# A change to a kernel

A Trainium2 kernel in Tile. Each change is traced through the code before it is run; then its result is given, and at the end why.

## The inputs

From the reference program:

~~~python
D_MODEL = 1024
BATCH = 1
SEQ = 128
DEPTH = 2
DEC_BATCH = 1
DEC_SEQ = 512
PAST_LEN = 128
GRID_W = 64
DIFF_HEADS = 4
DIFF_DH = 64
RET_HEADS = 4
RET_DK = 64
RET_DV = 128
RET_CHUNK = 128
MLA_HEADS = 4
MLA_Q_LORA = 384
MLA_KV_LORA = 256
MLA_NOPE = 128
MLA_ROPE = 64
MLA_V = 128
N_BRANCH = 3
BRANCH_W = 512
D_FF = 4 * D_MODEL
Q_BLOCK = 128
ROT_DIM = 64
ROPE_BASE = 10000.0
EPS = 1e-6
SPLIT_SIZES = (
    DIFF_HEADS * 2 * DIFF_DH,
    DIFF_HEADS * 2 * DIFF_DH,
    DIFF_HEADS * 2 * DIFF_DH,
    RET_HEADS * RET_DK,
    RET_HEADS * RET_DK,
    RET_HEADS * RET_DV,
    RET_HEADS * RET_DV,
    MLA_Q_LORA,
    MLA_KV_LORA,
    MLA_ROPE,
    N_BRANCH * D_MODEL,
)
D_IN = sum(SPLIT_SIZES)
kernel_name = "hybrid_diffretmla_diffusion_step"
F32 = jnp.float32
_first_inputs = setup_inputs
_narrow_inputs = setup_inputs
~~~

The reference program's inputs, by name, type and shape:

~~~text
x_prompt: float32 [1, 128, 1024]
x_sample: float32 [1, 512, 1024]
cache_diff_k: float32 [1, 2, 128, 8, 64]
cache_diff_v: float32 [1, 2, 128, 4, 128]
cache_mla_ckv: float32 [1, 2, 128, 256]
cache_mla_krope: float32 [1, 2, 128, 64]
state_ret: float32 [1, 2, 2, 4, 64, 128]
c: float32 [1, 1024]
c_ctx: float32 [1024]
w_mod: float32 [2, 1024, 6144]
b_mod: float32 [2, 6144]
norm1: float32 [2, 1024]
norm2: float32 [2, 1024]
w_in: float32 [2, 1024, 6848]
diff_qn: float32 [2, 64]
diff_kn: float32 [2, 64]
diff_lambda: float32 [2, 4, 64]
diff_subln: float32 [2, 128]
ret_decay: float32 [2, 2, 4]
ret_gn: float32 [2, 128]
mla_qa_norm: float32 [2, 384]
w_mla_qb: float32 [2, 384, 768]
mla_kva_norm: float32 [2, 256]
w_mla_kvb: float32 [2, 256, 1024]
mla_qn: float32 [2, 192]
mla_kn: float32 [2, 192]
w_branch: float32 [2, 3, 512, 1024]
w_out: float32 [2, 1024, 1024]
w_up: float32 [2, 1024, 4096]
w_down: float32 [2, 4096, 1024]
~~~

## The kernel

This version passes the check below. Parts that the changes do not touch are left out, as marked.

~~~python
from contextlib import ExitStack
import math
import concourse.bass as bass
import concourse.tile as tile
from concourse import mybir
from concourse._compat import with_exitstack
F32 = mybir.dt.float32
F32R = mybir.dt.float32r
AF = mybir.ActivationFunctionType
ALU = mybir.AluOpType
AX = mybir.AxisListType
PSUM = bass.MemoryType.PSUM
# ... lines 13 to 16 left out
T = 640
# ... lines 18 to 23 left out
@with_exitstack
def body(ctx, tc, ins, outs):
    nc = tc.nc
    DEPTH = ins["w_in"].shape[0]
    MUL, ADD, SUB = ALU.mult, ALU.add, ALU.subtract
    const = ctx.enter_context(tc.tile_pool(name="const", bufs=1))
# ... lines 30 to 37 stand in the diff
    cnt = [0]
    eng = dict(pe=0.0, a=0.0, v=0.0, p=0.0, sp=0.0, dma=0.0)
    LAT = dict(pe=0.2, a=0.146, v=0.114, p=0.12, dma=0.0)
    info = {}
    rel = {k: [0.0] * n for k, n in BUFS.items()}
    fin = [0.0]
# ... lines 44 to 95 left out
    def slot(t, cost):
        for a, b in held:
            if b <= t:
                continue
            if t + cost <= a:
                break
            t = b
        return t
    def begin(e, cost, reads, writes, fast):
        t = max(eng[e], after(e, reads, writes))
        return slot(t, cost) if shares(e, reads, writes, fast) else t
    slow = [27.0, 0.0]
    def est(e, cost, reads, writes, fast=False):
        t = begin(e, cost, reads, writes, fast)
        if shares(e, reads, writes, fast):
            held.append((t, t + cost))
# ... lines 112 to 122 left out
    def dma(out, in_, q="sp"):
        n = 4
        for s in out.shape:
            n *= s
        c = {"sp": 0.5, "p": 1.04, "a": 0.5}[q]
        t0 = max(eng[q], after("dma", [in_], [out]))
        eng[q] = t0 + c
        if n < 65536:
            e = max([e for t, e in sent[-48:] if t <= t0] + [t0 + 1.1]) + n / 360e3
        else:
            e = eng["dma"] = max(eng["dma"], t0 + 1.1) + n / 360e3
            sent.append((t0, e))
        note("dma", e + 0.9, [in_], [out])
        {"sp": nc.sync, "p": nc.gpsimd, "a": nc.scalar}[q].dma_start(out=out, in_=in_)
# ... lines 137 to 139 left out
    def get(tag, shape, dt=F32):
        avail[tag] -= 1
        assert avail[tag] >= 0, tag
        t = alloc(ps if tag in PS else sb, shape, dt, tag, BUFS[tag])
        owner[t.name] = tag
        rel[tag].sort()
        info[t.name] = [rel[tag].pop(0), {}, {}, 0.0]
        return t
    def free(*ts_):
        for t in ts_:
            tag = owner.pop(t.name)
            avail[tag] += 1
            rel[tag].append(info.pop(t.name)[3])
# ... lines 153 to 157 left out
    def need(**kw):
        while not has(kw):
            yield "idle"
# ... lines 161 to 166 left out
    def written(*ts_):
        while any(w > eng["pe"] for t in ts_ for w, _ in info[t.name][1].values()):
            yield "idle"
    def s5(dt=F32R, shape=(128, 2, T)):
        return get("s5", shape, dt)
    class Keys:
# ... lines 173 to 175 left out
        def hl(self, c0, c1, p0=0, p1=128):
# ... lines 177 to 181 left out
        def slot(self, g, c0, c1):
            if c0 >= 640:
                t, c0, c1 = self.x, c0 - 640, c1 - 640
            else:
                t = self.m
            return t[64 * g:64 * g + 64, g, c0:c1], t[64 - 64 * g:128 - 64 * g, g, c0:c1], t[:, g, c0:c1]
        def free(self):
            free(self.m, self.x)
# ... lines 190 to 200 left out
        def free(self):
            free(*self.t)
            if self.x is not None:
                free(self.x)
# ... lines 205 to 245 left out
    def side(gen, first=False):
# ... lines 247 to 249 left out
        else:
            sides.append(s)
# ... lines 252 to 270 left out
    def mm(out, lhsT, rhs, start, stop, beside=False):
        n = rhs.free_size()
        kind = 2 if lhsT.dtype != F32R else int(lhsT.shape[0] == 64)
        cost = max(0.222, n / 600.0) if kind == 2 else max(0.108, n / 2400.0 + 0.0135) + TURN.get((turn[0], kind), 0.0)
        turn[0] = kind
        est("pe", 0.02 if beside else cost, [lhsT, rhs], [out])
        nc.tensor.matmul(out, lhsT, rhs, start=start, stop=stop)
    def mm3(out, a, b, start, stop):
        (ah, al), (bh, bl) = a, b
        mm(out, ah, bh, start, False)
        mm(out, ah, bl, False, False)
        mm(out, al, bh, False, stop)
# ... lines 283 to 303 left out
    def tt(out, in0, in1, op, engs="v"):
        n = out.free_size()
        costs = {"v": c_dve(n)}
        if "p" in engs and not inps(out, in0, in1):
            costs["p"] = 0.15 + 0.0021 * n
        e = choose(costs, [in0, in1], [out])
        est(e, costs[e], [in0, in1], [out])
        (nc.vector if e == "v" else nc.gpsimd).tensor_tensor(out=out, in0=in0, in1=in1, op=op)
# ... lines 312 to 317 left out
    def cp(out, in_, engs="va", scale=None):
        costs = {"v": c_dve(out.free_size(), not inps(in_)), "a": c_act(in_)}
        costs = {e: costs[e] for e in engs}
        e = choose(costs, [in_] + aps(scale), [out], True)
        est(e, costs[e] + 0.05 * bool(aps(scale)), [in_] + aps(scale), [out], True)
        if e == "a":
            nc.scalar.activation(out=out, in_=in_, func=AF.Copy, **({} if scale is None else {"scale": scale}))
        elif scale is None:
            nc.vector.tensor_copy(out, in_)
        else:
            nc.vector.tensor_scalar(out=out, in0=in_, scalar1=scale, scalar2=None, op0=ALU.mult)
    def split(src, h, lo):
        cp(h, src)
        tt(lo, src, h, SUB, "vp")
    def splits(src, h, lo):
        yield "a"
        cp(h, src)
        yield "v"
        tt(lo, src, h, SUB, "vp")
# ... lines 337 to 342 left out
    def square(out, in_):
        if choose({"a": c_act(in_), "v": c_dve(out.free_size())}, [in_], [out]) == "a" or inps(in_):
            act(out, in_, AF.Square)
        else:
            tt(out, in_, in_, MUL)
    def two(a):
        return a.rearrange("p (a b) -> p a b", a=2)
    ident = const.tile([128, 128], F32, name="ident")
    ones = const.tile([128, 128], F32R, name="ones")
# ... lines 352 to 358 stand in the diff
    epst = const.tile([128, 1], F32, name="epst")
    pc = const.tile([128, 58], F32, name="pc")
    bmod = const.tile([128, 96], F32, name="bmod")
    cT = const.tile([128, 8, 32], F32, name="cT")
    modT = const.tile([128, DEPTH, 48, 2], F32, name="modT")
    AB = const.tile([128, DEPTH, 2, 2, 8], F32, name="AB")
    lam = const.tile([128, 2], F32, name="lam")
    lg = const.tile([128, 2, 2, 4], F32, name="lg")
    lgp = const.tile([128, 2, 2, 2], F32, name="lgp")
    cX = const.tile([128, 8, 2], F32, name="cX")
    nlb = const.tile([128, 2, 4], F32, name="nlb")
    decc = const.tile([128, 2, 2, 4], F32, name="decc")
# ... lines 371 to 390 left out
    def add_chunk(src, kt, w, sels):
        nchunk[0] += 1
        for s in sels:
            units.append((nchunk[0] - 1, src, kt, w, s))
    SLOTS = ("R0", "R1", "Mk", "M", "Q0", "Q1", "D0q", "D0k", "D0", "D1q", "D1k", "D1")
    def gat(l, slot):
        return ([2, 2, 0, 0, 8, 0, 0, 2, 2, 0, 2, 6], [2, 2, 0, 0, 8, 0, 2, 2, 0, 0, 2, 6] or [2, 2, 0, 0, 8, 0, 0, 2, 2, 0, 2, 6])[l][SLOTS.index(slot)]
    def plan(l):
        wi = ins["w_in"][l].rearrange("(k p) n -> p k n", p=128)
        def fm(o, n, src=wi, kt=8, k0=0):
            w = 1024 // kt
            for i in range(0, n, w):
                m = min(w, n - i)
                add_chunk(src[:, k0:k0 + kt, o + i:o + i + m], kt, m,
# ... lines 405 to 408 left out
        qb = ins["w_mla_qb"][l].rearrange("(k p) n -> p k n", p=128)
        kvb = ins["w_mla_kvb"][l].rearrange("(k p) n -> p k n", p=128)
        wb = [ins["w_branch"][l, i].rearrange("(k p) n -> p k n", p=128) for i in range(3)]
# ... lines 412 to 422 left out
        def gates(n):
            for _ in range(n // 2):
# ... lines 425 to 436 left out
        for p in range(2):
            qkv(p)
            gates(gat(l, f"Q{p}"))
# ... lines 440 to 448 left out
        wo = ins["w_out"][l].rearrange("(k p) n -> p k n", p=128)
        fm(0, 1024, wo)
        wu = ins["w_up"][l].rearrange("(k p) n -> p k n", p=128)
        wd = ins["w_down"][l].rearrange("(k p) n -> p k n", p=128)
# ... lines 453 to 464 left out
    alts = {2: "pt"}
# ... lines 466 to 470 left out
    def loader():
        for k in range(nchunk[0]):
            yield from need(stg=1)
            _, src, kt, w, _ = first_unit[k]
            t = get("stg", [128, 1024])
            v = t[:, 0:kt * w].rearrange("p (k n) -> p k n", k=kt)
            if isinstance(src, list):
                for i, x in enumerate(src):
                    dma(v[:, :, 64 * i:64 * i + 64], x)
            else:
                dma(v, src)
            staged[k] = (t, v)
            yield "idle"
    def feeder():
        for i, (key, _, kt, w, sel) in enumerate(units):
# ... lines 486 to 536 left out
    def gemm_half(w, xh, xl, kt, evac, c0, c1, ready=None, every=3, box=None):
# ... lines 538 to 542 left out
        for k in range(kt):
            if ready is not None:
                yield from until(lambda: ready(k, c0 // 320))
            for i, (W, X) in enumerate(((wh, xh), (wh, xl), (wl, xh))):
                mm(g, W[:, k, :], X(k)[:, c0:c1], k == 0 and i == 0, k == kt - 1 and i == 2)
# ... lines 548 to 550 left out
        if box is not None and not box:
            yield from need(f=1)
            box.append(ft())
# ... lines 554 to 558 left out
        for c0, c1 in H2:
            yield from gemm_half(w, xh, xl, kt, evac, c0, c1, ready)
        wfree(w)
    def gemm_raw(xh, xl, kt, scale=None):
        w = yield from wget()
        box = []
        for c0, c1 in H2:
            yield from gemm_half(w, xh, xl, kt, lambda g, a, b: cp(box[0][:, a:b], g, scale=scale), c0, c1, box=box)
        wfree(w)
        return box[0]
    def gemm_first(xh, xl, kt, evacs, ready, step=8):
        ws_ = []
        for _ in evacs:
            ws_.append((yield from wget()))
        bs = {}
        for k0 in range(0, kt, step):
            for h, (c0, c1) in enumerate(H2):
                if h not in bs:
                    bs[h] = []
                    for _ in evacs:
                        yield from until(lambda: has({"g": 1}) or (step < kt and has({"tp": 1})))
                        bs[h].append(bank("g" if has({"g": 1}) else "tp"))
                for k in range(k0, k0 + step):
                    yield from until(lambda: ready(k, h))
                    for w, b in zip(ws_, bs[h]):
                        for i, (W, X) in enumerate(((w[0], xh), (w[0], xl), (w[1], xh))):
                            mm(b[:, 0:c1 - c0], W[:, k, :], X(k)[:, c0:c1], k == 0 and i == 0, k == kt - 1 and i == 2)
# ... lines 586 to 593 left out
    def to_raw(r, scale=None, engs="va"):
        def ev(g, c0, c1):
            cp(r[:, c0:c1], g, engs, scale)
        return ev
    def rstd(mat, a, y, n, d, parts=()):
# ... lines 599 to 603 left out
        yield from need(sc=1)
        b = bank("sc")
        for i in range(2):
            if not parts:
                mm(b[:, i, 0:hn], mat[:, :].bitcast(F32), a[:, i * hn:i * hn + hn], True, True)
            for c, m, h, lo in parts:
                c0, c1 = max(c, i * hn), min(c + m, i * hn + hn)
                if c0 < c1:
                    for j, x in enumerate((h, lo)):
                        mm(b[:, i, c0 - i * hn:c1 - i * hn], mat, x[:, c0 - c:c1 - c], j == 0, j == 1)
        pt = b[:, :, 0:hn]
        a, y = a[:, 0:n], y[:, 0:n]
        yield "a"
        act(two(y), pt, AF.Ln, scale=1.0 / d, bias=epst[:, 0:1])
# ... lines 618 to 620 left out
        stt(two(a), pt, d * EPS, two(a), ADD, MUL)
        free(b)
        stt(y, a, 3.0 * d, y, SUB, MUL)
        yield "v"
    def row_sums(p, a, mat, n):
        for t in range(5):
            mm(p[:, n * t:n * t + n], a[:, 128 * t:128 * t + 128], mat, t == 0, t == 4)
    def row_rstd(y, z, n, d, fac, s=None):
# ... lines 629 to 632 left out
        act(a, y, AF.Square)
        yield "v"
        stt(a, z, d * EPS, a, ADD, MUL)
        stt(y, a, 3.0 * d, y, SUB, MUL)
        if s is None:
            ts(y, y, FAC[d] * fac)
        else:
            stt(y, y, FAC[d] * fac, s, MUL, MUL)
    def split2(src, Q, ql):
        for g in range(2):
            r = slice(64 * g, 64 * g + 64)
            yield "a"
# ... lines 645 to 651 stand in the diff
            h, lo, _ = keys.slot(g, c0, c1)
            yield from splits(src[r], h, lo)
    def rope(x, t, n=NL):
        m = x.shape[0]
        est("v", c_dve(n), [x[:, 0:n]], [t[:, 0:n]])
        nc.vector.stream_shuffle(out=t[:, 0:n], in_=x[:, 0:n], mask=SWAP)
        yield "v"
        tt(x[:, 0:n], x[:, 0:n], ropeC[0:m, 0:n], MUL, "vp")
        tt(t[:, 0:n], t[:, 0:n], ropeS[0:m, 0:n], MUL, "vp")
        yield "v"
        tt(x[:, 0:n], x[:, 0:n], t[:, 0:n], ADD)
        yield "v"
    def conditioning(c_st):
# ... lines 665 to 674 left out
        stt(sg, p0[:, 0:16], 0.0, t1, ALU.min, SUB)
        act(sg, sg, AF.Exp)
        for i in range(2):
            tt(cT[:, :, i], sg[:, 8 * i:8 * i + 8], p0[:, 8 * i:8 * i + 8], MUL)
# ... lines 679 to 686 left out
    def params(brow, rows, rows2):
        yield from until(lambda: "x" in done)
        yield from written(brow, rows)
        yield from need(tp=1)
# ... lines 691 to 694 left out
        cp(bmod, p1[:, 0:96])
        cp(pc[:, 0:32], p1[:, 128:160])
        free(brow, rows, p1)
        done["p"] = 1
        yield from until(lambda: "m" in done)
# ... lines 700 to 706 stand in the diff
        p1 = bank("tp")
        tr(p1[:, 0:26], rows2[0:26, 0:128], 26)
        yield
        cp(pc[:, 32:58], p1[:, 0:26])
        free(rows2, p1)
# ... lines 712 to 717 left out
        yield from need(f=3)
        dl, pr, tmp = ft(), ft(), ft()
        rd, u, d2, s, s2, acc = (tmp[:, 16 * i:16 * i + 16] for i in range(6))
        dma(dl[:, 0:512], ins["diff_lambda"].rearrange("l a d -> (l a d)").partition_broadcast(128), "p")
        dma(rd, ins["ret_decay"].rearrange("l a h -> (l a h)").partition_broadcast(128), "p")
        yield 6.0
        dv = dl[:, 0:512].rearrange("p (l a b d) -> p l a b d", l=2, a=2, b=2)
        pv = pr[:, 0:256].rearrange("p (l a d) -> p l a d", l=2, a=2)
        for l in range(2):
            tt(pv[:, l], dv[:, l, :, 0, :], dv[:, l, :, 1, :], MUL)
# ... lines 728 to 733 left out
        for l in range(2):
            li = 0.8 - 0.6 * math.exp(-0.3 * l)
            stt(lam[:, l:l + 1], s4[:, 2 * l + 1:2 * l + 2], -li, s4[:, 2 * l:2 * l + 1], ADD, SUB)
# ... lines 737 to 742 left out
        tt(s, u, d2, MUL)
        tt(s2, s, s, MUL)
        nc.vector.memset(acc, 1.0 / 19.0)
        for n in (17, 15, 13, 11, 9, 7, 5, 3, 1):
            tt(acc, acc, s2, MUL)
            ts(acc, acc, 1.0 / n, op0=ADD)
        tt(acc, acc, s, MUL)
# ... lines 750 to 764 left out
    def mod_load(hf, k):
        t = s5(F32, (128, 1024))
        for i, c in ((0, 1024 + 512 * hf), (512, 512 * hf)):
            dma(t[:, i:i + 512], ins["w_mod"][0, 128 * k:128 * k + 128, c:c + 512])
        return t
    def mod_mm(pm, k, t):
        for qd in range(4):
            mm(pm[32 * qd:32 * qd + 32, 0:256], cT[:, k, :], t[:, 256 * qd:256 * qd + 256], k == 0, k == 7, qd > 0)
# ... lines 773 to 786 left out
    def mod_fin(hf, pm):
        yield from need(f=1)
        m = ft()
        cp(m[:, 0:256], pm[:, 0:256])
        free(pm)
        yield "v"
        yield from need(tp=1)
# ... lines 794 to 798 left out
        pv = p2[:, 0:256].rearrange("p (b w q c) -> p b w q c", b=2, w=2, q=2)
        for w in range(2):
# ... lines 801 to 803 left out
            for c in range(2):
                tt(ov[:, :, :, c], pv[:, :, w, :, c], bm, ADD)
            mod_scale(0, t0, 4)
        free(p2)
    def mods(l, a, b, gap, start=lambda: True):
# ... lines 809 to 812 left out
        while todo or q:
            if accs is None:
                yield from need(p=4 - len(q))
                accs = [get("p", [128, T]) for _ in range(2)]
            while todo and len(q) < 2 and has({"p": 1}):
                t0, n, k = todo.pop(0)
                w = get("p", [128, T])
                dma(w[:, 0:128 * n], ins["w_mod"][l, 128 * k:128 * k + 128, 128 * t0:128 * (t0 + n)])
                q.append((t0, n, k, w))
# ... lines 822 to 835 left out
            if k == 7:
# ... lines 837 to 859 left out
                pv = p2[:, 0:2 * n].rearrange("p (j c) -> p j c", c=2)
# ... lines 861 to 902 left out
    def norm(l, which):
        base = 0 if which == 0 else 24
        hs, ts_, ok, shared = [], {}, set(), {}
        def half(b):
# ... lines 907 to 914 left out
            pt = shared["b"][:, b, 0:320]
# ... lines 916 to 926 left out
            for j in range(8):
# ... lines 928 to 936 left out
                tt(t, xt(j)[:, c0:c1], y, MUL, "vp")
# ... lines 938 to 961 left out
    def hl(s, c0=0, c1=T, p0=0, p1=128):
# ... lines 963 to 976 left out
    def softmax_tile(parts, base, n, r):
        yield from need(sc=1, p=1)
        p = get("p", [128, T])
        sc = bank("sc")
        halves = [(b, c1 - c0, parts(base + c0, base + c1)) for b, (c0, c1) in enumerate(H2 if n == T else ((0, n),))]
        last = len(halves[0][2]) - 1
        for i in range(last + 1):
            for b, m, ops in halves:
                mm(sc[:, b, 0:m], *ops[i], i == 0, i == last)
        sv = sc[:, :, 0:320] if n == T else sc[:, 0, 0:n]
# ... lines 987 to 994 left out
        free(sc)
        yield "v"
        return p, sm
    def pv_pair(Ps, v_of, dst):
        grp = ((0, 1), (2, 3), (4,))
        pts = []
        def prep(g):
            yield from need(tp=1, pt=1)
# ... lines 1003 to 1009 left out
            pt = get("pt", [128, 2, 512], F32R)
            pts.append(pt)
            yield from splits(tp[:, 0:n], pt[:, 0, 0:n], pt[:, 1, 0:n])
# ... lines 1013 to 1015 left out
        yield from need(pv=1)
        pb = bank("pv")
        pv = pb[:, 0:256]
        for gi, g in enumerate(grp):
            for i, kt in enumerate(g):
                c = slice(256 * i, 256 * i + 256)
                mm3(pv, v_of(kt), (pts[gi][:, 0, c], pts[gi][:, 1, c]), kt == 0, kt == 4)
# ... lines 1023 to 1027 left out
        dst(pv)
        free(pb)
    def pv_ctx(P, v, dst):
        yield from need(tp=1, pt=1)
        tp = bank("tp")
        tr(tp[:, 0:128], P[:, 0:128])
        free(P)
        pt = get("pt", [128, 2, 512], F32R)
        yield from splits(tp[:, 0:128], pt[:, 0, 0:128], pt[:, 1, 0:128])
        free(tp)
        yield ""
        yield from need(pv=1)
        pb = bank("pv")
        mm3(pb[:, 0:128], v, (pt[:, 0, 0:128], pt[:, 1, 0:128]), True, True)
        free(pt)
# ... lines 1043 to 1045 left out
    def to_cols(o, c0, n):
        return lambda pv: cp(o["t"][:, c0:c0 + n], pv)
    def start_o(o):
        yield from need(o=1)
        o["t"] = get("o", [128, T])
    def mla_scores(hd, qn, qr, ql, R, kn, kro, V):
        a = hd % 2
        pp = slice(64 * a, 64 * a + 64)
        vof = V.of(slice(128 * a, 128 * a + 128))
        o = {}
        def normed(p, sm, n):
            r = small(1)
            est("v", 0.08, [sm], [r])
            nc.vector.reciprocal(r, sm)
            cp(p[:, 0:n], p[:, 0:n], scale=r)
        def parts(qt):
# ... lines 1062 to 1069 stand in the diff
            for qt in (2 * st_, 2 * st_ + 1):
                p, sm = yield from softmax_tile(parts(qt), 0, T, R[:, qt:qt + 1])
                normed(p, sm, T)
                Ps.append(p)
            def go(Ps=Ps, st_=st_, f=fin[0]):
                yield from at(f)
# ... lines 1076 to 1078 left out
            pvq.append(go())
        p, sm = yield from softmax_tile(parts(4), 640, 128, R[:, 4:5])
        kn.free()
        free(qn)
        if a == 1:
            free(qr, ql)
            kro.free()
        normed(p, sm, 128)
        def go2(p=p, f=fin[0]):
            yield from at(f)
            yield from pv_ctx(p, vof(5), to_cols(o, 512, 128))
            if a == 1:
                V.free()
            yield ""
            dma(odram[2][:, hd, :], o["t"])
# ... lines 1094 to 1096 left out
        pvq.append(go2())
    def diff_scores(l, hd, q, ql, R, k, V):
        a = hd % 2
        vof = V.of(slice(128 * a, 128 * a + 128))
        o = {}
        def qtile(qt):
            n = T if qt < 4 else 128
            qc = slice(128 * qt, 128 * qt + 128)
# ... lines 1105 to 1112 stand in the diff
                if g == 0:
                    rs = small(2, "st2", 4)
                    est("v", 0.08, [sms[0]], [rs[:, 0:1]])
                    nc.vector.reciprocal(rs[:, 0:1], sms[0])
                    cp(ps_[0][:, 0:n], ps_[0][:, 0:n], scale=rs[:, 0:1])
# ... lines 1118 to 1123 left out
        for st_ in range(2):
            Ps = []
            for qt in (2 * st_, 2 * st_ + 1):
                Ps.append((yield from qtile(qt)))
# ... lines 1128 to 1132 left out
            pvq.append(go())
        p = yield from qtile(4)
        k.free()
        free(q, ql)
        def go2(p=p, f=fin[0]):
            yield from at(f)
            yield from pv_ctx(p, vof(5), to_cols(o, 512, 128))
            if a == 1:
                V.free()
            side(head_out(o["t"], col(P_SUB(l)), None, 0, hd, fin[0]))
        pvq.append(go2())
    def head_out(raw, gcol, gate, br, hd, f):
        yield from at(f)
        yield from need(t=2, f=int(br == 1))
# ... lines 1147 to 1160 left out
        if br == 1:
            yield from written(gt)
            yield "v"
            tt(raw, raw, gt, MUL, "vp")
# ... lines 1165 to 1167 left out
        if br == 0:
# ... lines 1169 to 1171 left out
            osd[hd] = os_
            yield from splits(raw, osd[hd][:, 0], osd[hd][:, 1])
        yield ""
        if br:
            dma(odram[br][:, hd, :], raw)
# ... lines 1177 to 1187 stand in the diff
        yield "v"
        stt(E, dist, lg[:, l, 0, hd:hd + 1], E, MUL, ALU.min)
        yield "a"
        act(E, E, AF.Exp)
        yield from need(p=2)
        qd = get("p", [128, T])
        dec = get("p", [128, T])
        for i in range(2):
            yield "a"
            act(dec[pp, 0:512], dist[pp, 384:896], AF.Exp, bias=decb[pp, l, i, pr:pr + 1],
                scale=lgp[pp, l, 0, pr:pr + 1] if i == 0 else lgn[pp, l, pr:pr + 1])
            yield "v"
            tt(qd[64 * i:64 * i + 64, 0:512], rq[pp, 0:512], dec[pp, 0:512], MUL)
# ... lines 1201 to 1206 stand in the diff
        free(qd)
        yield ""
        yield from until(lambda: "r0" in flag)
        yield from need(o=1, pv=1)
        raw = get("o", [128, T])
        st_ = {}
        def score(jt):
            yield from need(tp=1, p=1)
            n = 512 if jt < 4 else 128
            j0 = 128 * jt
# ... lines 1217 to 1223 stand in the diff
            tt(A[:, 0:n], sc[:, 0:n], E[:, e0:e0 + n], MUL)
            free(sc)
            yield from need(pt=1)
            As = get("pt", [128, 2, 512], F32R)
            yield from splits(A[:, 0:n], As[:, 0, 0:n], As[:, 1, 0:n])
            free(A)
            st_[jt] = (As, fin[0])
        pb = bank("pv")
        mm3(pb, (r0s[:, 0, hd], r0s[:, 1, hd]), (qds[:, 0], qds[:, 1]), True, False)
        free(qds)
        yield from score(0)
        for jt in range(5):
# ... lines 1236 to 1239 left out
            if jt < 4:
                mm3(pb, vof(jt), (As[:, 0], As[:, 1]), False, jt == 3)
                free(As)
                if jt == 3:
                    yield "a"
                    cp(raw[:, 0:512], pb)
                    free(pb)
                    free(E)
            else:
                yield from need(pv=1)
                pb = bank("pv")
# ... lines 1251 to 1253 left out
                cp(raw[:, 512:640], pb[:, 0:128])
                free(pb)
        if a == 1:
            free(rqs, rql[0], rks)
            V.free()
            if hd == 3:
                free(r0s)
        f = fin[0]
        retn[0] += 1
        yield from until(lambda: "gate" in flag)
        side(head_out(raw, col(P_GN(l)), flag["gate"], 1, hd, f))
    def vgemm(xh, xl, ctx, vc):
        V = Vals(ctx)
# ... lines 1267 to 1269 left out
        for kh in range(2):
            w = yield from wget()
            wh, wl = w[0], w[1]
            for t0, nt in groups:
                if kh == 0:
                    gs[t0] = bank("g")
                g = gs[t0].rearrange("p (b c) -> p b c", b=2)
                for t in range(nt):
                    tk = slice(128 * (t0 + t), 128 * (t0 + t) + 128)
                    for k in range(4):
                        kk = 4 * kh + k
                        mm(g[:, t], xh(kk)[:, tk], wh[:, k], kk == 0 and t == 0, False)
                        mm(g[:, t], xh(kk)[:, tk], wl[:, k], False, False)
                        mm(g[:, t], xl(kk)[:, tk], wh[:, k], False, kk == 7 and t == nt - 1)
                        if k % 2:
                            yield
                if kh:
                    if t0 == 4:
                        cp(vc, g[:, 0])
                    h_, l_ = V.tiles(5 if ctx and t0 == 4 else t0, nt)
                    cp(h_, g[:, 0:nt])
                    tt(l_, g[:, 0:nt], h_, SUB)
# ... lines 1292 to 1294 left out
        return V
    def sig(x, f, times=False):
        yield from at(f)
        yield from need(t=1)
# ... lines 1299 to 1304 left out
        if not times:
            stt(x, x, 0.0, t, ALU.min, SUB)
# ... lines 1307 to 1309 left out
        else:
            stt(t, x, 0.0, t, ALU.min, SUB)
# ... lines 1312 to 1314 left out
            tt(x, x, t, MUL, "vp")
            free(t)
        yield ""
    def layer(l):
# ... lines 1319 to 1330 left out
        def gates(n):
            for _ in range(n):
# ... lines 1333 to 1336 left out
                    dma(gdram[:, 8 * i + t, :], s)
                    free(s)
                    gdone[i] += 1
                side(go())
        flag = {}
        def r0_load():
# ... lines 1343 to 1348 stand in the diff
            yield from splits(r0, r0s[:, 0], r0s[:, 1])
            free(r0)
            flag["r0"] = 1
        def rkv_fin(p, rk, vc, f):
            yield from at(f)
            yield from until(lambda: "g" in done)
            yield from need(tp=1, ost=2)
# ... lines 1356 to 1358 left out
            kd = get("ost", [128, 2, 2, 64])
# ... lines 1360 to 1363 left out
            sto = get("ost", [128, 2, 128])
# ... lines 1365 to 1367 left out
            for a in range(2):
                mm(tp[:, 128 * a:128 * a + 128], kd[:, a].rearrange("p b c -> p (b c)"),
                   vc[:, 128 * a:128 * a + 128], True, True)
            yield "v"
            cp(sto, tp[:, 0:256].rearrange("p (a b) -> p a b", a=2))
# ... lines 1373 to 1377 left out
        for p in range(2):
            if p == 0:
                yield from need(f=2)
                rq, rk = ft(), ft()
                yield from gemm_first(xh, xl, 8, [to_raw(rq), to_raw(rk, 0.125)], hok, 8 if l else 4)
# ... lines 1383 to 1387 left out
            else:
                rq = yield from gemm_raw(xh, xl, 8)
                rk = yield from gemm_raw(xh, xl, 8, 0.125)
            yield from need(s5=2)
            rqs, rks, rql = s5(), s5(), []
            pflag = [{}, {}]
            def rprep(rq=rq, rk=rk, rqs=rqs, rql=rql, rks=rks, pflag=pflag, f=fin[0]):
                yield from at(f)
                yield from need(t=1)
                t = tt_()
                yield from rope(rk, t)
                for g in range(2):
                    r = slice(64 * g, 64 * g + 64)
                    yield from splits(rk[r], rks[r, g], rks[64 - 64 * g:128 - 64 * g, g])
# ... lines 1402 to 1409 stand in the diff
                    x["qk"] = 1
            side(rprep())
            for t in range(2):
                raw = yield from gemm_raw(xh, xl, 8)
                def silu(raw=raw, o=gdram[:, 24 + 2 * p + t, :], x=pflag[t], f=fin[0]):
# ... lines 1415 to 1419 left out
            yield from need(s5=2, m=1)
            vc = get("m", [128, 256])
            V = yield from vgemm(xh, xl, False, vc)
            side(rkv_fin(p, rk, vc, fin[0]))
            for a in range(2):
# ... lines 1425 to 1431 stand in the diff
        ckraw, krraw = get("m", [128, 256]), get("m", [128, 256])
        dma(ckraw, ins["cache_mla_ckv"][0, l])
        dma(krraw[:, 0:64], ins["cache_mla_krope"][0, l])
        yield from need(s5=2, kc=1)
        ckv_s = s5(F32)
        ckv_f = [ckv_s[:, t, :] for t in range(2)]
        ckv_c = get("kc", [128, 2, 128])
# ... lines 1439 to 1441 left out
        def ckv_prep():
# ... lines 1443 to 1447 left out
            tt(q, q, y, ADD, "vp")
# ... lines 1449 to 1451 left out
            yield from need(ost=1)
            ost = get("ost", [128, 256])
            for t in range(2):
# ... lines 1455 to 1463 left out
                cp(ost[:, 128 * t:128 * t + 128], tp[:, 0:128])
                cp(ckv_c[:, t], tp[:, 128:256])
# ... lines 1466 to 1468 left out
            dma(outs[4][0, l], ost[:, 0:256])
            free(ost)
            ready["ckv"] = 1
        side(ckv_prep())
        yield from need(kr=1)
        krt = get("kr", [128, 768])
        kr = krt[0:64]
        def ev_kr(g, c0, c1):
            if c0 == 0:
                cp(kr[:, 0:320], g[0:64])
            else:
                cp(kr[:, 320:512], g[0:64, 0:192])
                cp(kr[:, 640:768], g[0:64, 192:320])
        yield from gemm(xh, xl, 8, ev_kr)
        def kr_prep(f):
            yield from at(f)
            yield from need(tp=1, ost=1)
            tp = bank("tp")
            tr(tp[0:64, 0:128], krraw[:, 0:64])
            tr(tp[:, 128:192], kr[:, 640:768], 64)
            free(krraw)
            ost = get("ost", [128, 256])
            yield "v"
            cp(kr[:, 512:640], tp[0:64, 0:128])
            cp(ost[:, 0:64], tp[:, 128:192])
            free(tp)
            yield "a"
            dma(outs[5][0, l], ost[:, 0:64])
            free(ost)
            act(krt[64:128], kr, AF.Square)
            yield "v"
            ts(kr, kr, col(P_KR(l))[0:64])
# ... lines 1501 to 1503 left out
            yield from rope(kr, t[0:64])
            free(t)
            ready["kr"] = 1
        side(kr_prep(fin[0]))
        yield from gates(gat(l, "Mk"))
        yield from need(f=3)
        qa_f = [ft() for _ in range(3)]
        for t in range(3):
            yield from gemm(xh, xl, 8, to_raw(qa_f[t]))
        yield from need(s5=3)
        qa = [s5() for _ in range(3)]
        qs = small(5, "qs", 2)
        qs2 = small(5, "qs", 2)
        def qa_prep():
# ... lines 1518 to 1520 left out
            for t in (1, 2):
# ... lines 1522 to 1524 left out
                tt(q, q, y, ADD, "vp")
            free(y)
            for t in range(3):
                yield "a"
                g = col(P_QA(l, t))
                cp(qa[t][:, 0], qa_f[t], scale=g)
                yield "v"
                stt(qa[t][:, 1], qa_f[t], g, qa[t][:, 0], MUL, SUB)
# ... lines 1533 to 1541 left out
            tt(qs2, qs, qs, MUL)
# ... lines 1543 to 1545 left out
        def dq_prep(hd, raw, dst, R, f):
# ... lines 1547 to 1552 left out
            yield ""
            yield from need(tp=1)
            p = bank("tp")
            row_sums(p, q, bones[:, 0:128:64].bitcast(F32), 2)
            yield from row_rstd(R, p[:, 0:10], 10, 64, 64.0 ** -0.5)
            free(p)
# ... lines 1559 to 1566 stand in the diff
            f = fin[0]
            yield from at(f)
            ready["d", 0, hd] = 1
        def dk_prep(hd, raw, dst, f):
            yield from at(f)
# ... lines 1572 to 1578 left out
            p = hd // 2
# ... lines 1580 to 1584 left out
            c_ = slice(128 * (hd % 2), 128 * (hd % 2) + 128)
            tr(tp[:, 128:256], state["ckr", p][:, c_])
            yield "v"
            cp(state["dko", p][:, c_], tp[:, 0:128])
# ... lines 1589 to 1597 left out
            if hd % 2 == 1:
                yield ""
                yield from until(lambda: ("d", 1, hd - 1) in ready)
# ... lines 1601 to 1603 left out
            ready["d", 1, hd] = 1
        def dcols(p):
# ... lines 1606 to 1609 left out
            dma(ckr, ins["cache_diff_k"][0, l].rearrange("t g d -> t (g d)")[:, cols_])
            dsts, Rs = [[], []], []
            for which in range(2):
                for t in range(2):
                    raw = yield from gemm_raw(xh, xl, 8)
                    yield from need(s5=1, kc=which)
                    dst = s5() if which == 0 else Keys()
                    if which == 0:
                        Rs.append(small(10, "rd", 8))
# ... lines 1619 to 1621 left out
                    dsts[which].append(dst)
                yield from gates(gat(l, f"D{p}{'qk'[which]}"))
            yield from need(s5=2, vx=1, m=2)
            cv, vc = get("m", [128, 256]), get("m", [128, 256])
            dma(cv, ins["cache_diff_v"][0, l].rearrange("t h d -> t (h d)")[:, 256 * p:256 * p + 256])
            V = yield from vgemm(xh, xl, True, vc)
            def vfin(f):
# ... lines 1629 to 1631 left out
                yield from splits(cv, V.t[0][:, 4], V.t[1][:, 4])
# ... lines 1633 to 1636 left out
            def go(a):
                hd = 2 * p + a
                yield from until(lambda: ("d", 0, hd) in ready and ("d", 1, hd) in ready and ("dv", p) in ready)
                yield from diff_scores(l, hd, dsts[0][a], state["ql", hd], Rs[a], dsts[1][a], V)
            for a in range(2):
                scoreq.append(go(a))
        def qkv(p):
            yield from until(lambda: "ckv" in ready and "kr" in ready)
            yield from need(s5=4, kc=2, vx=1, f=1)
            ckv = [Keys() for _ in range(2)]
# ... lines 1647 to 1651 left out
            V = Vals()
            for t0, nt in ((0, 2), (2, 2), (4, 1), (5, 1)):
# ... lines 1654 to 1656 left out
                for t in range(nt):
                    tk = 128 * (t0 + t)
                    for k in range(2):
                        xh_, xl_ = ckv[k].hl(tk, tk + 128)
                        mm(g[:, t], xh_, wv[0][:, k], k == 0, False)
                        mm(g[:, t], xh_, wv[1][:, k], False, False)
                        mm(g[:, t], xl_, wv[0][:, k], False, k == 1)
                h_, l_ = V.tiles(t0, nt)
                cp(h_, g[:, 0:nt])
                tt(l_, g[:, 0:nt], h_, SUB)
# ... lines 1667 to 1669 left out
            def k_prep(a, r, rx, kn, f):
                yield from at(f)
                pp = slice(64 * a, 64 * a + 64)
# ... lines 1673 to 1677 left out
                tt(q[64:128], q[64:128], krt[64:128], ADD, "vp")
# ... lines 1679 to 1683 left out
                tt(q[pp], kr, y[0:64], MUL, "vp")
# ... lines 1685 to 1687 left out
                for c0, c1 in ((0, 640), (640, 768)):
                    yield from splitk(q[:, c0:c1], kro, c0, c1, (a,))
# ... lines 1690 to 1695 left out
            for a in range(2):
# ... lines 1697 to 1700 left out
                for c0, c1 in ((0, 320), (320, 640), (640, 768)):
# ... lines 1702 to 1706 left out
                    cp(r[:, c0:c1] if c0 < T else rx[:, 0:128], g)
# ... lines 1708 to 1710 left out
                rks_.append((r, rx, fin[0]))
# ... lines 1712 to 1715 left out
            yield from need(s5=3, kc=3)
            kro = Keys()
# ... lines 1718 to 1724 left out
            def ev_rr(g, c0, c1):
                act(sqr[:, c0:c1], g, AF.Square)
                cp(rr[:, c0:c1], g, scale=col(P_QR(l)))
# ... lines 1728 to 1730 left out
            qr = s5()
            qlr = []
            def rr_prep(f):
                yield from at(f)
                yield from need(t=1)
# ... lines 1736 to 1743 stand in the diff
                ready["q", p, 2] = 1
            side(rr_prep(fin[0]))
            def q_prep(a, r, qn, R, f):
                yield from at(f)
                pp = slice(64 * a, 64 * a + 64)
# ... lines 1749 to 1752 left out
                tt(q[pp], q[pp], sqr[pp], ADD, "vp")
                yield "a"
                g = col(P_QN(l))
                cp(qn[:, 0], r, scale=g)
                yield "v"
                stt(qn[:, 1], r, g, qn[:, 0], MUL, SUB)
# ... lines 1759 to 1767 left out
                tt(z, pz[:, 0:5], qs2, MUL)
# ... lines 1769 to 1774 left out
            for a in range(2):
                r = yield from gemm_raw(ah, al, 3)
                yield from need(s5=1)
                qn = s5()
                qns.append(qn)
                Rs.append(small(5, "rm", 4))
                side(q_prep(a, r, qn, Rs[a], fin[0]))
            if p == 1:
                free(*qa)
            def go(a):
                hd = 2 * p + a
# ... lines 1786 to 1788 left out
                yield from mla_scores(hd, qns[a], qr, qlr[0], Rs[a], kns[a], kro, V)
            for a in range(2):
                scoreq.append(go(a))
        def o_load():
            for i in (1, 2, 0):
# ... lines 1794 to 1800 left out
                of = [s5(F32) for _ in range(2)]
# ... lines 1802 to 1805 left out
                for j in range(4):
                    yield from need(s5=1)
                    os_.append(s5())
# ... lines 1809 to 1813 left out
        def g_load():
            for i in (1, 2, 0):
                yield from until(lambda: gdone[i] == 8)
                for t in range(8):
# ... lines 1818 to 1821 left out
                    gq.append(s)
                    yield 0.5
        yield from gates(gat(l, "M"))
        for p in range(2):
            yield from qkv(p)
            yield from gates(gat(l, f"Q{p}"))
# ... lines 1828 to 1843 left out
        def m_fin(t, s, c0, c1, f):
            yield from at(f)
            a = acc[t // 2][:, t % 2, c0:c1]
            tt(a, a, s[:, c0:c1], ADD, "vp")
# ... lines 1848 to 1854 left out
            cp(m[:, 0, c0:c1], a)
            yield "v"
            tt(m[:, 1, c0:c1], a, m[:, 0, c0:c1], SUB, "vp")
# ... lines 1858 to 1864 left out
        for i in (1, 2, 0):
# ... lines 1866 to 1869 left out
            for t in range(8):
                if i == 1 and t % 2 == 0:
                    yield from need(s5=1)
                    acc.append(s5(F32))
# ... lines 1874 to 1982 left out
        yield from need(s5=1)
# ... lines 1984 to 2044 left out
        ld.append([mod_load(1, k) for k in range(8)])
# ... lines 2046 to 2100 left out
def _constants():
# ... lines 2102 to 2113 left out
    dist = (np.arange(896)[None, :] - 384 - np.arange(128)[:, None]).astype(f)
# ... lines 2115 to 2117 left out
def kernel(**inputs):
# ... lines 2119 to 2131 left out
    for i, shape in enumerate(_out_shapes(named["w_in"].shape[0])):
        outs.append(nc.dram_tensor(f"out_{i}_dram", shape, _mybir.dt.float32, kind="ExternalOutput").ap())
# ... lines 2134 to 2137 left out
~~~

## The check

Each version is built for the chip and then run in the instruction-level simulator with its race detector on. The run must end, and the outputs must be finite and agree with the reference within bounds. A version can fail by a data race, a semaphore race, a deadlock, NaN or inf, wrong values, a read of memory that it has not written, or a refusal by the build. The simulator fills memory that was never written with NaN and refuses most reads of bytes that still belong to an earlier tile. Tile gives a tile its slot at its first write; tiles of one tag take their slots in the order in which the code first writes them, while other ready work may be reordered; a deadlock over slots is found when the kernel is built.

## Change 1, to the kernel above

~~~diff
--- before.py
+++ after.py
@@ -30,8 +30,8 @@
     sb = ctx.enter_context(tc.tile_pool(name="sb", bufs=1))
     ps = ctx.enter_context(tc.tile_pool(name="ps", bufs=1, space=PSUM))
     dr = ctx.enter_context(tc.tile_pool(name="dr", bufs=1, space=DRAM))
-    BUFS = {"s5": 20, "kc": 5, "vx": 2, "f": 7, "t": 3, "p": 5, "pt": 2, "w": 2, "stg": 2, "kr": 1, "m": 4,
-            "o": 2, "ost": 2, "g": 3, "sc": 1, "tp": 2, "pv": 1}
+    BUFS = {"s5": 20, "kc": 5, "vx": 2, "f": 6, "t": 3, "p": 5, "pt": 2, "w": 2, "stg": 2, "kr": 1, "m": 4,
+            "o": 2, "q": 1, "ost": 2, "g": 3, "sc": 1, "tp": 2, "pv": 1}
     PS = ("g", "sc", "tp", "pv")
     avail = dict(BUFS)
     owner = {}
@@ -352,7 +352,6 @@
     bones = const.tile([128, 128], F32R, name="bones")
     ropeC = const.tile([128, 512], F32, name="ropeC")
     ropeS = const.tile([128, 512], F32, name="ropeS")
-    dist = const.tile([128, 896], F32, name="dist")
     posc = const.tile([128, 4], F32, name="posc")
     decb = const.tile([128, 2, 2, 2], F32, name="decb")
     lgn = const.tile([128, 2, 2], F32, name="lgn")
@@ -645,7 +644,9 @@
             cp(Q[r, g], src[r])
             cp(Q[64 - 64 * g:128 - 64 * g, g], src[r])
             yield "v"
-            tt(ql[r], src[r], Q[r, g], SUB, "vp")
+            tt(ql[r, g], src[r], Q[r, g], SUB, "vp")
+            yield "a"
+            cp(ql[64 - 64 * g:128 - 64 * g, g], ql[r, g])
     def splitk(src, keys, c0, c1, gs=(0, 1)):
         for g in gs:
             r = slice(64 * g, 64 * g + 64)
@@ -700,7 +701,6 @@
         dma(ropeC, ins["const_rope"][0], "p")
         dma(ropeS, ins["const_rope"][1], "p")
         dma(posc, ins["const_posc"], "p")
-        dma(dist, ins["const_dist"], "p")
         yield from until(lambda: "r" in done)
         yield from written(rows2)
         yield from need(tp=1)
@@ -1062,8 +1062,8 @@
             q = slice(128 * qt, 128 * qt + 128)
             def at_(c0, c1):
                 kh, kl = kn.hl(c0, c1)
-                rh, _, r2 = kro.slot(a, c0, c1)
-                return [(qn[:, 0, q], kh), (qn[:, 0, q], kl), (qn[:, 1, q], kh), (qr[:, a, q], r2), (ql[pp, q], rh)]
+                r2 = kro.slot(a, c0, c1)[2]
+                return [(qn[:, 0, q], kh), (qn[:, 0, q], kl), (qn[:, 1, q], kh), (qr[:, a, q], r2), (ql[:, a, q], r2)]
             return at_
         for st_ in range(2):
             Ps = []
@@ -1105,8 +1105,8 @@
             ps_, sms = [], []
             for g in range(2):
                 def parts(c0, c1):
-                    kh, _, k2 = k.slot(g, c0, c1)
-                    return [(q[:, g, qc], k2), (ql[64 * g:64 * g + 64, qc], kh)]
+                    k2 = k.slot(g, c0, c1)[2]
+                    return [(q[:, g, qc], k2), (ql[:, g, qc], k2)]
                 p, sm = yield from softmax_tile(parts, 0 if qt < 4 else 640, n, R[:, 2 * qt + g:2 * qt + g + 1])
                 ps_.append(p)
                 sms.append(sm)
@@ -1177,11 +1177,12 @@
         free(raw)
         heads[br] += 1
         heads["n"] += 1
-    def ret_head(l, hd, rq, rqs, rql, rks, V, r0s, flag):
+    def ret_head(l, hd, rq, rqs, rql, rks, V, r0s, dists, flag):
         a = hd % 2
         pp = slice(64 * a, 64 * a + 64)
         pr = hd // 2
         vof = V.of(slice(128 * a, 128 * a + 128))
+        dist = dists["dist"]
         yield from need(s5=1)
         E = s5(F32, (128, 896))
         ts(E, dist, nlb[:, l, hd:hd + 1])
@@ -1201,6 +1202,8 @@
         free(dec)
         if a == 1:
             free(rq)
+        if hd == 3:
+            free(dist)
         yield from need(pt=1)
         qds = get("pt", [128, 2, 512], F32R)
         yield from splits(qd[:, 0:512], qds[:, 0], qds[:, 1])
@@ -1217,7 +1220,7 @@
             i0 = 0 if jt < 4 else 512
             sc = bank("tp")
             mm(sc[:, 0:n], rks[:, a, j0:j0 + 128], rqs[:, a, i0:i0 + n], True, False)
-            mm(sc[:, 0:n], rks[pp, a, j0:j0 + 128], rql[0][pp, i0:i0 + n], False, True)
+            mm(sc[:, 0:n], rks[:, a, j0:j0 + 128], rql[0][:, a, i0:i0 + n], False, True)
             A = get("p", [128, T])
             yield "v"
             e0 = 384 - j0 if jt < 4 else 384
@@ -1343,6 +1346,9 @@
             yield from need(s5=2)
             r0, r0s = s5(F32, (128, 4, 128)), s5(F32R, (128, 2, 4, 128))
             flag["s"] = r0s
+            yield from need(s5=1)
+            flag["dist"] = s5(F32, (128, 896))
+            dma(flag["dist"], ins["const_dist"])
             for a in range(2):
                 dma(r0[64 * a:64 * a + 64], ins["state_ret"][0, l, a].rearrange("h d e -> d h e"))
             yield from written(r0)
@@ -1402,8 +1408,8 @@
                 yield "v"
                 yield from rope(rq, t)
                 free(t)
-                yield from need(f=1)
-                rql.append(get("f", [128, T], F32R))
+                yield from need(q=1)
+                rql.append(get("q", [128, 2, T], F32R))
                 yield from split2(rq, rqs, rql[0])
                 yield ""
                 for x in pflag:
@@ -1425,7 +1431,7 @@
                 def go(a=a, p=p, rq=rq, rqs=rqs, rql=rql, rks=rks, V=V, x=pflag[a]):
                     yield from until(lambda: "qk" in x and "r0" in flag and "g" in done)
                     x["r0"] = 1
-                    yield from ret_head(l, 2 * p + a, rq, rqs, rql, rks, V, flag["s"], x)
+                    yield from ret_head(l, 2 * p + a, rq, rqs, rql, rks, V, flag["s"], flag, x)
                 pvq.append(go())
             yield from gates(gat(l, f"R{p}"))
         yield from need(m=2)
@@ -1559,8 +1565,8 @@
             yield "v"
             yield from rope(raw, q)
             free(q)
-            yield from need(f=1)
-            ql = get("f", [128, T], F32R)
+            yield from need(q=1)
+            ql = get("q", [128, 2, T], F32R)
             state["ql", hd] = ql
             yield from split2(raw, dst, ql)
             free(raw)
@@ -1736,8 +1742,8 @@
                 t = tt_()
                 yield from rope(rr, t)
                 free(t)
-                yield from need(f=1)
-                qlr.append(get("f", [128, T], F32R))
+                yield from need(q=1)
+                qlr.append(get("q", [128, 2, T], F32R))
                 yield from split2(rr, qr, qlr[0])
                 free(rr)
                 yield ""
~~~

### Trace

1. The hunks in order.
   - `BUFS`: "f" goes from 7 to 6, and a tag "q" with one slot is added.
   - Constants: the `dist` tile [128, 896] goes.
   - `split2`: `ql` gains a group axis and a mirrored copy.
   - `params`: the DMA into `dist` goes.
   - `mla_scores`, `diff_scores`: the low query operand becomes 128 partitions against the full key slot.
   - `ret_head`: new argument `dists`, `free(dist)` at head 3, full-height low matmul.
   - `r0_load`: one more "s5" slot, filled by DMA from `const_dist`.
   - `rprep`, `dq_prep`, `rr_prep`: `ql` comes from "q" as [128, 2, T].
   - `go` passes `flag` as `dists`.

2. Space per partition. One "f" slot is 640 × 4 = 2560 B, `dist` was 896 × 4 = 3584 B, and a "q" slot is 2 × 640 × 4 = 5120 B. The net is 5120 − 2560 − 3584 = −1024 B. `dist` in "s5" needs 3584 B of the 5120 B slot, just as `E` already does with the same shape. Space shrinks.

3. Does `split2` write all of `ql` before it is read? For g = 0, `tt(ql[r, g], ...)` writes partitions 0–63 of group 0, and `cp(ql[64 - 64 * g:128 - 64 * g, g], ql[r, g])` writes partitions 64–127. For g = 1 the first writes 64–127 of group 1 and the second writes 0–63. All 128 × 2 × 640 elements are written. The readers wait on flags set after `split2`: "qk" for retention, `ready["d", 0, hd]` for diff and `ready["q", p, 2]` for MLA.

4. Are these operations legal? The subtraction has both inputs, `src[r]` and `Q[r, g]`, starting at partition 64g, so one quadrant. The copy has a single SBUF input, and it moves between partition halves just as `cp(Q[64 - 64 * g:...], src[r])` does, on VectorE or ScalarE. It reads what the subtraction wrote, possibly from another engine or the same one. Tile tracks that read after write and issues the wait. The output stays float32r, written by a compute instruction. No illegal operand is found.

5. Are the products right? In `Keys.slot`, group g holds the high part on partitions 64g to 64g+63 and the low part on the other half. `rks[r, g]` and `rks[64 - 64 * g:...]` follow the same layout. The old second matmul gave ql·kh over 64 rows. The new one, with `ql` the same on both halves, gives ql·kh + ql·kl. That adds the small product that was dropped before, so it moves the sum toward the exact value. Counts of operands in `parts` are unchanged (5 and 2), so `i == 0` and `i == last` still start and stop each group. In retention the flags remain True/False, then False/True. Output columns are unchanged. The values hold.

6. Who writes `dist` under its new name? `r0_load` sets `flag["dist"]`, issues the DMA, and only later sets `flag["r0"] = 1`. `go` waits for "r0" in `flag` before calling `ret_head`, which takes `dists["dist"]`. `flag` is the layer's dictionary, while `x` is `pflag[a]`; `go` passes `flag["s"], flag, x` in the order of the signature. Tile orders the first read of `dist` behind the DMA. Each layer makes its own `flag` and loads again, so the free at head 3 leaves nothing stale.

7. Is `dist` read after `free(dist)`? In `ret_head` it is read by the two operations making `E` and by the two `dec` activations, all before the free. After it only `E` is used. Heads are appended to `pvq` as 0, 1, 2, 3, so head 3 is the last user if that queue runs in order; its runner is left out. The printed lines that used the constant are all in `ret_head`. Closed on the printed code.

8. Can the extra "s5" holder starve the pool of 20? The normalised activations take 8 on the evident count (eight k-tiles, high and low each); the lines that allocate them are left out. Pair 0 holds `rqs`, `rks` and two for V: 12. `r0s` and `dist` make 14. Pair 1 adds four: 18. `E` is 19. The next main request, `need(s5=2)` for `ckv_s`, fires only with two available and takes one in the printed lines: 18 + 1 = 19 leaves one for `E`; with `E` already held it waits. Head 1 then returns pair 0's four.

9. Does `r0_load` hold and wait? It holds `r0` and `r0s` and asks for a third. With the main line at 8 + 4 + 4 = 16, the total is 18 and a third is there. If `ckv_s` is also taken, 19 are held and the third is the twentieth; `r0` is then freed and `E` gets it. The later `need(s5=3)` for `qa` and `need(s5=4)` in `qkv` wait for ret heads, which do not wait for them. At MLA p = 0 the set is 8 + 3 `qa` + `ckv_s` + 2 V + 3 keys + `qr` + 2 `qn` = 20, the whole pool, with `dist` gone by then.

10. Can one "q" slot deadlock? Users in program order are: retention pair 0, pair 1, MLA p = 0, p = 1, then diff heads 0 to 3. Pair 0 frees `rql[0]` at head 1, pair 1 at head 3, MLA at a == 1, and diff after each head. Each holder's release needs its own scores, not a later user's `ql`. `rprep` of pair 1 blocks holding `rq`, with `t` freed first; head 0 and head 1 need only their own operands.

11. Could a later side take the slot first? `dq_prep` of heads 0 and 1 can both wait in `need(q=1)`, and `scoreq` wants head 0 first. If head 1 got it, head 0 could never run. Sides are appended with `sides.append(s)` and head 0 starts earlier, but the lines that choose the next side are left out. If they poll in list order, the earliest waiter wins. This stays the open risk.

12. Does "f" at 6 suffice? With `rq` of both pairs and three `qa_f`, five are held, leaving one for `need(t=2, f=int(br == 1))`. Earlier, both `rql` tiles could take two of seven on top of those five, so there was less room. In diff, at most three raws wait on "q" while one head runs, which leaves three.

13. Slot order inside Tile: every `get("q")` comes after the previous `free`, itself after the emission of the last matmul that reads it, and `split2` writes the tile right away. The next write waits for matmuls already earlier in program order, so no cycle forms.

14. Weighing. No fault is established. The riskiest new access is the read of `dist` through `flag`, closed by `"r0" in flag`. The riskiest allocation is the single "q" slot, whose order rests on the unseen side scheduler; if it fails, it fails as a hang. The forecast is a pass, with deadlock as the main alternative.

Verdict before the run: it passes the check (chance of passing: 75 in 100).

### Result

The version passed the check. It also gave the right result on a Trainium2 chip.

## Why change 1 passed

A near version was refused by the build:

~~~text
ValueError: Not enough space for pool "sb" with 210.8125 kb per partition, max_allocated=0 in MemoryType.SB. There was 195.8125 kb per partition left
  Pool allocated at kernel.py:30
  line 2141, in kernel: body(tc, aps, outs)
~~~

From that version to this one (the hunks that bear on the fault; 2 others are left out):

~~~diff
--- before.py
+++ after.py
@@ -31,6 +31,6 @@
     ps = ctx.enter_context(tc.tile_pool(name="ps", bufs=1, space=PSUM))
     dr = ctx.enter_context(tc.tile_pool(name="dr", bufs=1, space=DRAM))
-    BUFS = {"s5": 20, "kc": 5, "vx": 2, "f": 7, "t": 3, "p": 5, "pt": 2, "w": 2, "stg": 2, "kr": 1, "m": 4,
-            "o": 2, "q": 3, "ost": 2, "g": 3, "sc": 1, "tp": 2, "pv": 1}
+    BUFS = {"s5": 20, "kc": 5, "vx": 2, "f": 6, "t": 3, "p": 5, "pt": 2, "w": 2, "stg": 2, "kr": 1, "m": 4,
+            "o": 2, "q": 1, "ost": 2, "g": 3, "sc": 1, "tp": 2, "pv": 1}
     PS = ("g", "sc", "tp", "pv")
     avail = dict(BUFS)
@@ -353,5 +353,4 @@
     ropeC = const.tile([128, 512], F32, name="ropeC")
     ropeS = const.tile([128, 512], F32, name="ropeS")
-    dist = const.tile([128, 896], F32, name="dist")
     posc = const.tile([128, 4], F32, name="posc")
     decb = const.tile([128, 2, 2, 2], F32, name="decb")
@@ -707,5 +702,4 @@
         dma(ropeS, ins["const_rope"][1], "p")
         dma(posc, ins["const_posc"], "p")
-        dma(dist, ins["const_dist"], "p")
         yield from until(lambda: "r" in done)
         yield from written(rows2)
@@ -1184,9 +1178,10 @@
         heads[br] += 1
         heads["n"] += 1
-    def ret_head(l, hd, rq, rqs, rql, rks, V, r0s, flag):
+    def ret_head(l, hd, rq, rqs, rql, rks, V, r0s, dists, flag):
         a = hd % 2
         pp = slice(64 * a, 64 * a + 64)
         pr = hd // 2
         vof = V.of(slice(128 * a, 128 * a + 128))
+        dist = dists["dist"]
         yield from need(s5=1)
         E = s5(F32, (128, 896))
@@ -1208,4 +1203,6 @@
         if a == 1:
             free(rq)
+        if hd == 3:
+            free(dist)
         yield from need(pt=1)
         qds = get("pt", [128, 2, 512], F32R)
@@ -1350,4 +1347,7 @@
             r0, r0s = s5(F32, (128, 4, 128)), s5(F32R, (128, 2, 4, 128))
             flag["s"] = r0s
+            yield from need(s5=1)
+            flag["dist"] = s5(F32, (128, 896))
+            dma(flag["dist"], ins["const_dist"])
             for a in range(2):
                 dma(r0[64 * a:64 * a + 64], ins["state_ret"][0, l, a].rearrange("h d e -> d h e"))
@@ -1432,5 +1432,5 @@
                     yield from until(lambda: "qk" in x and "r0" in flag and "g" in done)
                     x["r0"] = 1
-                    yield from ret_head(l, 2 * p + a, rq, rqs, rql, rks, V, flag["s"], x)
+                    yield from ret_head(l, 2 * p + a, rq, rqs, rql, rks, V, flag["s"], flag, x)
                 pvq.append(go())
             yield from gates(gat(l, f"R{p}"))
~~~

The easiest place to break is SBUF space. A "q" slot of [128, 2, T] in fp32 is 2 × 640 × 4 = 5120 B, 5 KiB. The near version keeps `"f": 7`, `"q": 3` and the constant `dist`, and the message puts pool "sb" at 210.8125 KiB with 195.8125 left, 15 over.

This version drops one "f" slot (2.5 KiB) and two "q" slots (10 KiB), so "sb" needs 198.3125. Taking `dist` (896 × 4 = 3.5 KiB) out of `const` raises what is left to 199.3125. It fits with 1 KiB spare. By the same sums, without the "f" cut it would need 200.8125, and without moving `dist` only 195.8125 would be left; both would be refused (not run). The rule is the message's: a pool must fit in what earlier pools leave.

`dist` now borrows an "s5" slot, already 5 KiB. `dma(flag["dist"], ins["const_dist"])` comes before `flag["r0"] = 1`, for which each `go` waits, and `if hd == 3:` guards `free(dist)`, after the `dec` activations.

One "q" slot sufficed in this run: in the printed lines each owner's `free` waits for its own pair's or head's scores and not for a later owner's `ql`, while the order in which waiting owners take the slot rests on left-out lines. `split2` fills both halves of `ql`, so the full-height low matmul only adds ql·kl.

The trace in hindsight. Step 2 decided the space question: −1024 B net is exactly the 1 KiB spare that the message implies, since 210.8125 less three "q" slots is 195.8125, the whole room before the change. Steps 3, 5 and 6 close the data risks. Step 13's "right away" is loose: `split2` yields and writes `Q` before it writes `ql`, but with one slot no other "q" tile can be taken in between.

Step 8's eight activation slots, step 7's queue order and step 11's polling order rest on left-out lines. Step 12 is a guess: its "which leaves three" does not count the K raws, which `gemm_raw` also draws from "f", nor does its five count `rk`. The pass settles the doubt of step 11 and the room in "f" and "s5" for this build only, not the reasons given.

To carry over. When a change adds a pool tag or enlarges a tile, sum the slot bytes of every altered count and moved constant against the room left, then check that each owner of a single slot frees it without needing a later owner.
